# Transformer layers with gated FFNs and stick-breaking, forgetting and memory attention

A Trainium2 kernel in Tile, and a series of changes to it. Each change is traced through the code, then its result is given.

Each layer runs a gated feed-forward block, a mixing block and a second feed-forward block over 512 tokens of width 1024, with residual rows in the four tiles of `hT`. The mixing block merges three attention branches: memory heads, `stick_head` and `fox_head`. Most matrix products use high and low F32R parts of their operands and accumulate in eight one-bank PSUM tiles, four tagged "mm" and four tagged "z". `Queue` holds projection and weight jobs that `weave` interleaves with the attention generators, while `BUFS` sets SBUF slots per tag and `RINGS` bounds the fetches ahead. Tile derives the semaphores from the tiles that instructions share; `keep_in_program_order` and `in_order` additionally fix parts of the schedule.

## The inputs

The reference program's inputs, by name, type and shape:

~~~text
x: float32 [1, 512, 1024]
mem: float32 [1, 256, 1024]
ffn1_pre_g: float32 [2, 1024]
ffn1_post_g: float32 [2, 1024]
ffn1_w_gate: float32 [2, 1024, 2816]
ffn1_w_up: float32 [2, 1024, 2816]
ffn1_w_down: float32 [2, 2816, 1024]
mix_pre_g: float32 [2, 1024]
mix_post_g: float32 [2, 1024]
w_in: float32 [2, 1024, 3592]
b_forget: float32 [2, 8]
mem_norm_g: float32 [1024]
w_mem_kv: float32 [2, 1024, 1024]
w_gate: float32 [2, 1024, 3072]
b_gate: float32 [2, 3072]
w_br_sb: float32 [2, 512, 1024]
w_br_fox: float32 [2, 512, 1024]
w_br_mem: float32 [2, 512, 1024]
w_out: float32 [2, 1024, 1024]
ffn2_pre_g: float32 [2, 1024]
ffn2_post_g: float32 [2, 1024]
ffn2_w_gate: float32 [2, 1024, 2816]
ffn2_w_up: float32 [2, 1024, 2816]
ffn2_w_down: float32 [2, 2816, 1024]
~~~

## The kernel

This version passes the check below. Parts that the changes do not touch are left out, as marked.

~~~python
import itertools
from contextlib import ExitStack, contextmanager
import concourse.bass as bass
import concourse.tile as tile
from concourse import mybir
from concourse.masks import make_identity
from concourse._compat import with_exitstack
F32 = mybir.dt.float32
F32R = mybir.dt.float32r
BF16 = mybir.dt.bfloat16
AF = mybir.ActivationFunctionType
ALU = mybir.AluOpType
AX = mybir.AxisListType
PSUM = bass.MemoryType.PSUM
P = 128
EPS = 1e-6
@with_exitstack
def kernel_body(
    ctx: ExitStack,
    tc: tile.TileContext,
    x: bass.AP,
    mem: bass.AP,
# ... lines 23 to 45 left out
):
    nc = tc.nc
    _, S, D = x.shape
    M = mem.shape[1]
    L = w_in.shape[0]
    NT = S // P
    ND = D // P
    MT = M // P
    HD = 64
    NP = 4
    NH = 8
    HEAD_ROWS = ((slice(0, HD), slice(HD, P), 0), (slice(HD, P), slice(0, HD), 1))
    NMH = 4
    NF = 22
    FC = 8
    NC = 2
    TRI = (0, 512, 896, 1152)
    TRIW = 1280
    QLO = (0, 128, 256, 256)
    cst = ctx.enter_context(tc.tile_pool(name="cst", bufs=1))
    sb = ctx.enter_context(tc.tile_pool(name="sb", bufs=1))
    ps = ctx.enter_context(tc.tile_pool(name="ps", bufs=1, space=PSUM))
    nc.scalar.preload_act_table_set("natural_log_exp_and_others")
    ident = cst.tile([P, P], F32, name="ident")
    make_identity(nc, ident)
    ident16 = cst.tile([P, P], BF16, name="ident16")
    eps_t = cst.tile([P, 1], F32, name="eps_t")
    nc.vector.memset(eps_t[:], D * EPS)
    one_t = cst.tile([P, 1], F32, name="one_t")
    nc.vector.memset(one_t[:], 1.0)
    causal16 = cst.tile([P, P], BF16, name="causal16")
    sel = cst.tile([104, NH], F32, name="sel")
    def tmp(name):
        return sb.tile([P, S], F32, tag="f32t", bufs=5, name=name)
    BUFS = {"u": 2, "v": 6, "q": 2, "k": 2, "o": 8, "tri": 2, "raw": 2, "rs": 1, "cs": 1, "wh": 4, "wl": 4, "f": 4}
    def stile(shape, tag, name, dt=F32R):
        return sb.tile(shape, dt, tag=tag, bufs=BUFS[tag], name=name)
    def blk(tag, name):
        return stile([P, 2, S], tag, name)
    def pbank(tag, name):
        return ps.tile([P, S], F32, tag=tag, bufs=4, name=name)
    gain_srcs = (ffn1_pre_g, ffn1_post_g, mix_pre_g, mix_post_g, ffn2_pre_g, ffn2_post_g)
    memg = cst.tile([P, ND], F32, name="memg")
    nbgate = cst.tile([P, L, 3 * ND], F32, name="nbgate")
    bfor = cst.tile([NH, L], F32, name="bfor")
    def vectors():
        vecs, n = tmp("vecs"), L * 3 * ND
        nc.gpsimd.dma_start(vecs[0:ND, 0:P], mem_norm_g.rearrange("(d p) -> d p", p=P))
        nc.gpsimd.dma_start(vecs[0:n, P:2 * P], b_gate.rearrange("l (d p) -> (l d) p", p=P))
        yield 0.0
        pt = pbank("z", "vecs_t")
        nc.tensor.transpose(pt[:, 0:ND], vecs[0:ND, 0:P], ident[0:ND, 0:ND])
        nc.tensor.transpose(pt[:, P:P + n], vecs[0:n, P:2 * P], ident[0:n, 0:n])
        nc.scalar.copy(memg[:], pt[:, 0:ND])
        nc.scalar.mul(nbgate[:].rearrange("p l d -> p (l d)"), pt[:, P:P + n], -1.0)
        yield 0.2
    def gain_row(i, l, tag, name):
        t = stile([P, D], tag, name, F32)
        nc.sync.dma_start(t[:], gain_srcs[i][l:l + 1, :].broadcast_to([P, D]))
        return t
    def more_constants():
        later = tc.keep_in_program_order
        later(nc.vector.tensor_copy(ident16[:], ident[:]))
        t0 = tmp("c0")
        later(nc.vector.memset(t0[:, :P], 0.0))
        nc.gpsimd.affine_select(out=t0[:, 256:256 + P], in_=t0[:, :P], pattern=[[-1, P]], compare_op=ALU.is_ge,
                                fill=-1e30, base=0, channel_multiplier=1)
        later(nc.vector.tensor_copy(causal16[:], t0[:, 256:256 + P]))
        t1 = tmp("c1")
        later(nc.vector.memset(t1[:104, :8], 0.0))
        for c in (0, 32, 64, 96):
            later(nc.vector.tensor_scalar(t1[c:c + 8, :8], ident[c:c + 8, c:c + 8], -1.0, None, ALU.mult))
        later(nc.vector.tensor_copy(sel[:], t1[:104, :8]))
        with nc.allow_non_contiguous_dma(reason="small vectors"):
            nc.gpsimd.dma_start(bfor[:], b_forget.rearrange("l h -> h l"))
    @contextmanager
    def in_order(*engines):
# ... lines 123 to 125 left out
        traced = nc.cur_bb.bb.instructions
        at = next(k for k in reversed(range(len(traced))) if traced[k] is mark or traced[k].name == mark.name) + 1
        nosync = mybir.DependencyInfo(mybir.DependencyClass.NoSync, mybir.DependencyReason.DATA)
        for e in engines:
            prev = next((i for i in reversed(traced[:at]) if i.engine == e.engine), None)
            for i in traced[at:]:
                if i.engine == e.engine:
                    if prev is not None:
                        tc.add_manual_dep(i, prev.name, nosync, reason="in_order")
                    prev = i
    HALVES = (slice(0, S // 2), slice(S // 2, S))
    FULL = slice(0, S)
    def split(h_ap, l_ap, src, scale=None, later=False):
        if scale is None:
            both = [nc.scalar.copy(h_ap, src)]
            make = lambda: nc.vector.tensor_tensor(l_ap, src, h_ap.bitcast(F32), ALU.subtract)
        else:
            both = [nc.scalar.activation(h_ap, src, AF.Copy, scale=scale)]
            make = lambda: nc.vector.scalar_tensor_tensor(l_ap, src, scale, h_ap.bitcast(F32), ALU.mult, ALU.subtract)
        if later:
            return make
        both.append(make())
        if Q.pinned:
            for ins in both:
                tc.keep_in_program_order(ins)
    def log1p_exp(t, z, bias=0.0):
        nc.scalar.activation(t, z, AF.Exp, bias=bias)
        nc.vector.tensor_scalar(t, t, 2.0 ** 62, None, ALU.min)
        nc.scalar.activation(t, t, AF.Ln, bias=one_t[:t.shape[0]])
    def sigmoid_neg(t, z, bias):
        log1p_exp(t, z, bias=bias)
        nc.vector.scalar_tensor_tensor(t, z, bias, t, ALU.add, ALU.max)
        nc.scalar.activation(t, t, AF.Exp, scale=-1.0)
    def mm3(pt, lh, ll, rh, rl, start, stop, free=False):
        nc.tensor.matmul(pt, lh, rh, start=start, stop=False, skip_group_check=free)
        nc.tensor.matmul(pt, lh, rl, start=False, stop=False, skip_group_check=free)
        nc.tensor.matmul(pt, ll, rh, start=False, stop=stop, skip_group_check=free)
# ... lines 163 to 173 left out
    def quad_act(ts):
        return lambda k, c=FULL: (ts[k // 4][:, k % 4, 0, c], ts[k // 4][:, k % 4, 1, c])
    def list_act(ts):
        return lambda k, c=FULL: (ts[k][:, 0, c], ts[k][:, 1, c])
    PE_US = 1 / 2370.0
    class Unit:
        def __init__(self, src, k0, nk, c0, ncol, name, scale=None):
            self.tags, self.place = ("wh", "wl"), "raw"
            self.src, self.k0, self.nk, self.c0, self.ncol, self.name, self.scale = src, k0, nk, c0, ncol, name, scale
            self.h = self.raw = None
        def waits(self):
            return self.raw is None and self.h is None
# ... lines 186 to 192 left out
        def load(self):
            if self.h is not None:
                return
            self.fetch()
            self.split_from(self.raw[:])
            self.loaded()
        def loaded(self):
            self.raw = None
            Q.took(self.place, -1)
            Q.fetch_ahead()
        def split_from(self, raw, **how):
            shape = [P, self.nk, self.ncol]
            if isinstance(self.tags, str):
                both = stile([P, 2] + shape[1:], self.tags, "w_" + self.name)
                self.h, self.l = both[:, 0], both[:, 1]
            else:
                self.h = stile(shape, self.tags[0], "wh_" + self.name)[:]
                self.l = stile(shape, self.tags[1], "wl_" + self.name)[:]
            return split(self.h, self.l, raw, scale=self.scale, **how)
    class BlockUnit(Unit):
        BLOCKS = ((0, 0), (1, 0), (0, 0), (1, 1), (1, 1), (0, 0), (1, 0))
        def __init__(self, n, src, rows, k0, nk, ncol, keep, name, place="raw"):
            super().__init__(src, k0, nk, 0, ncol, name)
            self.n, self.rows, self.keep, self.fetched, self.place = n, rows, keep, False, place
        def waits(self):
            return not self.fetched
        def block(self, dst, b):
            r = (b[0] * self.rows + self.k0) * P
            return nc.sync.dma_start(dst, self.src[r:r + self.nk * P, b[1] * self.ncol:(b[1] + 1) * self.ncol]
                                     .rearrange("(k p) c -> p k c", p=P))
        def fetch(self):
            if self.fetched:
                return
            self.fetched = True
            if self.n == 2:
                tc.keep_in_program_order(self.block(self.keep.get(self.k0), (0, 1)))
            Q.took(self.place, 1)
            self.raw = stile([P, self.nk, self.ncol], self.place, "raw_" + self.name, F32)
            self.block(self.raw[:], self.BLOCKS[self.n])
        def load(self):
            if self.h is not None:
                return
            self.fetch()
            src = raw = self.raw[:]
            if self.n in (2, 3, 5, 6):
                t = self.keep.get(self.k0)
                src = raw if self.n == 5 else t
                a, b = (t, raw) if self.n in (2, 5) else (raw, t)
                ins = nc.vector.tensor_tensor(src, a, b, ALU.subtract)
                if Q.pinned:
                    tc.keep_in_program_order(ins)
            self.split_from(src)
            self.loaded()
    class Keep:
        def __init__(self, make):
            self.make, self.got = make, {}
        def get(self, *key):
            if key not in self.got:
                self.got[key] = self.make(*key)
            return self.got[key]
    def wpair(src, ktiles, c0, name, scale=None):
        return [Unit(src, k, min(4, ktiles - k), c0, 256, f"{name}_{k}", scale) for k in range(0, ktiles, 4)]
    RINGS = {"raw": BUFS["raw"], "o": 0}
    class Queue:
        AHEAD = 4
        def __init__(self):
            self.jobs, self.at, self.gen, self.hold = [], 0, None, False
            self.chains, self.t = [], 0.0
            self.fetched = {place: 0 for place in RINGS}
            self.pinned = False
            self.since = 0.0
        def add(self, units, run, ready=None):
            self.jobs.append((units, run, ready))
            return len(self.jobs)
# ... lines 267 to 285 left out
        def load_ahead(self, n=AHEAD):
            ahead, i = 0, self.at + 1
            while i < len(self.jobs) and ahead < n:
                for un in self.jobs[i][0]:
                    un.load()
                    ahead += 1
                i += 1
            self.hold = False
# ... lines 294 to 301 left out
        def fetch_ahead(self):
            for units, _, _ in self.jobs[self.at:]:
                for un in units:
                    if un.waits():
                        if un.place in RINGS and self.fetched[un.place] == RINGS[un.place]:
                            return
                        un.fetch()
        def took(self, place, n):
            if place in RINGS:
                self.fetched[place] += n
        def until(self, n):
            while self.at < n and self.step(n) is not None:
                pass
        def past(self, n, us_, limit):
            self.until(n)
            while self.at == n and self.since < us_ and self.step(limit) is not None:
                pass
        def spawn(self, chain):
            self.chains.append([self.t, chain])
        def weave(self, chain, limit, must=0):
            self.chains, self.t = [], 0.0
            if chain is not None:
                self.spawn(chain)
            while self.chains or self.at < must:
                c = min(self.chains, key=lambda c: c[0]) if self.chains else None
                if c is not None and c[0] <= self.t:
                    kind, us_ = next(c[1], (None, 0.0))
                    if kind is None:
                        self.chains.remove(c)
                    elif kind == "pe":
                        self.t += us_
                    else:
                        c[0] = self.t + us_
                    continue
                dt = self.step(limit)
                if dt is not None:
                    self.t += dt
                else:
                    assert self.chains or self.at >= must
                    self.t = max([self.t] + [min(c[0] for c in self.chains)] if self.chains else [self.t])
    Q = Queue()
    hT = []
    hsave = nc.dram_tensor("hsave", (NT, P, D), F32, kind="Internal").ap()
    HF = (slice(0, S), slice(S, D))
    FULL_D = slice(0, D)
    def new_h(name):
        hT[:] = [stile([P, D], "o", f"h{name}_{t}", F32) for t in range(NT)]
    assert D == 32 * 32
    RS = -16.0
# ... lines 351 to 362 left out
    class Sub:
        def __init__(self, name, g_post, g_pre, half, tag, slack=0.0):
            self.slack = slack
            self.name, self.g_post, self.g_pre, self.half, self.tag = name, g_post, g_pre, half, tag
            self.done, self.us = set(), []
        def ready(self, tiles):
            return lambda: self.done.issuperset(tiles)
        def begin(self):
            self.fs = [stile([P, D], "f", f"f{self.name}_{t}", F32) for t in range(NT)]
        def gains(self, quick=False):
# ... lines 373 to 386 left out
            self.sf, self.sh = ([sb.tile([P, 6], F32, tag="ns" + x, bufs=NT, name=f"n{x}{self.name}_{t}")
                                 for t in range(NT)] for x in "fh")
        def squared(self, src, st, a, junk):
            nc.scalar.activation(junk, src, AF.Square, accum_out=st[:, a:a + 1])
        def scaled(self, dst, src, hf):
            c = RS * (0.5 if self.half else 1.0)
            nc.vector.scalar_tensor_tensor(dst, src, c, self.gp[:, HF[hf]], ALU.mult, ALU.mult)
        def alloc(self):
            if not self.us:
                self.us = [stile([P, 4, 2, S], "u", f"us_{self.name}_{i}") for i in range(2)]
        def result(self, t, hf, src):
            sq = tmp(f"sq{self.name}_{t}_{hf}")
            self.squared(src, self.sf[t], hf, sq[:])
            self.scaled(self.fs[t][:, HF[hf]], src, hf)
# ... lines 401 to 410 left out
        def normed(self, t, parts=(FULL_D,)):
            r = rstd(self.sh[t], 0)
            for c in parts:
                nc.vector.scalar_tensor_tensor(self.fs[t][:, c], hT[t][:, c], r, self.gq[:, c], ALU.mult, ALU.mult)
# ... lines 415 to 433 left out
    W_H, W_U = 4.8, (8.0, 7.0, 6.5, 6.5)
    NG = 2
    ORDER = (0, 2, 1, 3, 4, 5, 6)
    SUM = (0, 1, 2, 0, 2, 0, 0)
    TO = ((0, 0), (0, 0), (1, 1), (0, 1), (0, 1), (1, 1), (1, 0))
    park = [nc.dram_tensor(f"park{i}", (NT, P, D), F32, kind="Internal").ap() for i in range(2 * L)]
    def ffn(l, src, wg, wu, wd, dst, name, spare, parked, plan, aside=None):
# ... lines 441 to 445 left out
        def hidden_rows(i):
            if i not in hr:
                hr[i] = stile([P, FC // 2, S], ("k", "tri")[i // 2], f"hr{name}_{i}", F32)
            return hr[i]
        def hidden(f, pg, pu):
            s = tmp(f"s{name}_{f}")
            nc.scalar.activation(s[:], pg[:], AF.Silu)
            if f < f0:
                nc.vector.tensor_tensor(hidden_rows(2 * f // FC)[:, f % (FC // 2)], pu[:], s[:], ALU.mult)
                return
            nc.vector.tensor_tensor(s[:], pu[:], s[:], ALU.mult)
            hid[f] = blk(tags[f - f0], f"hid{name}_{f}")
            split(hid[f][:, 0], hid[f][:, 1], s[:])
            if f == NF - 1:
                tc.keep_in_program_order(nc.scalar.preload_act_table_set("natural_log_exp_and_others"))
        def halved(f, ug, uu, half):
            if half == 0:
                st["p"] = [pbank("mm", f"p{x}{name}_{f + m}") for x in "gu" for m in range(2)]
            else:
                leave()
                Q.hold, Q.pinned = False, True
                Q.load_ahead()
                Q.pinned = False
            c = HALVES[half]
            for uns, pts in ((ug, st["p"][:2]), (uu, st["p"][2:])):
                for low in (False, True):
                    for un in uns:
                        for k, (m, pt) in itertools.product(range(un.nk), enumerate(pts)):
                            kk, cols = un.k0 + k, slice(m * P, (m + 1) * P)
                            wh, wl = un.h[:, k, cols], un.l[:, k, cols]
                            ah, al = act(kk, c)
                            if low:
                                nc.tensor.matmul(pt[:, c], wh, al, start=False, stop=False, skip_group_check=True)
                                nc.tensor.matmul(pt[:, c], wl, ah, start=False, stop=kk == ND - 1, skip_group_check=True)
                            else:
                                nc.tensor.matmul(pt[:, c], wh, ah, start=kk == 0 and half == 0, stop=False, skip_group_check=True)
                            yield (1 + low) * S // 2 * PE_US
            if half == 1:
                for m in range(2):
                    hidden(f + m, st["p"][m], st["p"][2 + m])
        def leave():
            if parked is not None:
                for t in range(NT):
                    nc.sync.dma_start(parked[t], hT[t][:])
            RINGS["o"] = 4
            Q.fetch_ahead()
        def back():
            RINGS["o"] = 0
            new_h(f"f{name}")
            for t in range(NT):
                if parked is not None:
                    nc.sync.dma_start(hT[t][:], parked[t])
                else:
                    nc.sync.dma_start(hT[t][:], x[0, t * P:(t + 1) * P, :])
        def gates(f, ug, ms=range(2)):
            if ms[0] == 0:
                st[f] = [pbank("mm", f"pg{name}_{f + m}") for m in range(2)]
            for m in ms:
                yield from gemm(st[f][m][:], ug, m, act)
        def ups(f, uu, ms=range(2)):
            for m in ms:
                pu = pbank("mm", f"pu{name}_{f + m}")
                yield from gemm(pu[:], uu, m, act)
                hidden(f + m, st[f][m], pu)
        def block(i, j, part):
            return src.us[j][:, :, part, HALVES[i]]
        def sums():
            whole = lambda nm: stile([P, 4, S // 2], "f", nm + name, F32)[:]
            tt = nc.vector.tensor_tensor
            def fp32(i, j):
                t = whole(f"x{i}{j}")
                tt(t, block(i, j, 0).bitcast(F32), block(i, j, 1).bitcast(F32), ALU.add)
                return t
            def pair(n, t):
                h, l = (stile([P, 4, S // 2], "o" if n == 4 else "v", f"u{x}{name}_{n}")[:] for x in "hl")
                split(h, l, t)
                st["u", n] = h, l
            x21 = fp32(1, 0)
            yield
            s = fp32(1, 1)
            yield
            tt(s, x21, s, ALU.add)
            yield
            pair(2, s)
            x11 = fp32(0, 0)
            yield "S1"
            tt(s, s, x11, ALU.subtract)
            pair(3, s)
            yield "S2"
            tt(x11, x11, x21, ALU.subtract)
            tt(s, block(0, 1, 0).bitcast(F32), s, ALU.subtract)
            yield "S3"
            tt(s, s, block(0, 1, 1).bitcast(F32), ALU.add)
# ... lines 539 to 541 left out
        def beside(gen, steps, every):
            for i, us_ in enumerate(gen):
                if i % every == every - 1:
                    next(steps, None)
                yield us_
        def in_product(n):
            if n in (0, 1, 6):
                i, j = ((0, 0), (0, 1), None, None, None, None, (1, 1))[n]
                return [block(i, j, part) for part in range(2)]
            return st["u", n]
# ... lines 552 to 606 left out
        def down_from(t, hf, pt):
            nc.scalar.copy(pt, dst.fs[t][:, HF[hf]])
# ... lines 609 to 668 left out
        def plain(f):
            ug = wpair(wg[l], ND, f * P, f"g{name}_{f}")
            uu = wpair(wu[l], ND, f * P, f"u{name}_{f}")
            return ug, uu
# ... lines 673 to 713 left out
    def down(w, ktiles, act, name, dst, marks, before, begun=None):
        PAIRS = ((0, 1), (2, 3))
# ... lines 716 to 740 left out
        def first():
            for un in uns[1] + marks["next"][0]:
                un.load()
            before()
            dst.gains()
            yield from tiles(uns[0], 0, PAIRS[0])
        def second():
            again = iter(uns[2])
            yield from tiles(uns[1], 1, PAIRS[1], lambda: next(again).load())
# ... lines 750 to 757 left out
    mem_rstd = cst.tile([P, MT, 2], F32, name="mem_rstd")
# ... lines 759 to 795 left out
    def mem_kv(l, mn, ks, vs):
        mact = lambda k: (mn[0][:, k], mn[1][:, k])
        def keys(c, un):
# ... lines 799 to 803 left out
            ks.append(kt)
        def values(c, un):
            vt = stile([P, 2, MT, 256], "v", f"mv{l}_{c}")
            pt = yield from vproj(un, mact, range(MT), f"pmv{l}_{c}")
            split(vt[:, 0].rearrange("p t c -> p (t c)"), vt[:, 1].rearrange("p t c -> p (t c)"), pt[:])
            vs.append(vt)
# ... lines 810 to 829 left out
    def tri_tile(name):
        t = stile([P, 1 + 2 * TRIW // P, P], "tri", name)
        nc.gpsimd.memset(t[:, 0].bitcast(F32), 0.0)
        return t
    def tri_part(t, part, kt, lo=0):
        n = (1 + part) * TRIW // P if kt == NT - 1 else 1 + part * TRIW // P + TRI[kt] // P
        if lo:
            return t[:, 0:n + 1:n]
        return t[:, n:n + NT - kt]
    def attend(pv, j, vts, pj, tri, ot, name):
        r, rl, _ = HEAD_ROWS[j]
        for kt in range(NT):
            lo = QLO[kt]
            v = vts[kt // 2][:, 2 * (kt % 2) + pj, 2 * j:2 * j + 2, :].rearrange("p e c -> p (e c)")
            for part in range(2):
                nc.tensor.matmul(pv[:, lo:], v, tri_part(tri, part, kt, kt * P - lo), start=(kt == 0 and part == 0),
                                 stop=(kt == NT - 1 and part == 1), skip_group_check=True)
        s = tmp("s" + name)
        nc.scalar.copy(s[r], pv[rl])
        nc.vector.tensor_tensor(s[r], pv[r], s[r], ALU.add)
        split(ot[r, 0], ot[r, 1], s[r])
    def transposed(ptile, name):
        tri = tri_tile("pt" + name)
        for kt in range(NT):
            pt = pbank("z", f"pt{name}_{kt}")
            for i in range(kt, NT):
                nc.tensor.transpose(pt[:, i * P:(i + 1) * P], ptile[i][:, kt * P:(kt + 1) * P], ident[:])
            split(tri_part(tri, 0, kt), tri_part(tri, 1, kt), pt[:, kt * P:].rearrange("p (a b) -> p a b", b=P))
        return tri
    CUT = NT * P + P
    def cuts(name):
        t = stile([P, CUT], "rs", "cut" + name, F32)
        nc.gpsimd.memset(t[:], 1.0)
        for c, before in ((CUT - 2 * P, 1), (CUT - P, 0)):
            o = t[:, c - before:c + P]
            nc.gpsimd.affine_select(out=o, in_=o, pattern=[[-1, P + before]], compare_op=ALU.not_equal, fill=0.0,
                                    base=before - 1, channel_multiplier=1)
        return t
    def stick_head(q, k, vts, pj, j, cut, ot, name):
        ptile = {}
        for rows in ((3,), (2,), (1, 0)):
            pz = pbank("z", f"z{name}_{rows[0]}")
            w0 = (rows[0] + 1) * P
            for i in rows:
                o = pz[:, (rows[0] - i) * 2 * P:][:, :max((i + 1) * P, 2 * P)]
                for kk in (j, 2 + j):
                    nc.tensor.matmul(o, q[:, j, i * P:(i + 1) * P], k[:, kk, :o.shape[1]], start=(i == rows[0] and kk == j),
                                     stop=(kk == 2 + j), skip_group_check=True)
            w = w0 + (len(rows) - 1) * P
            zr, t = pz[:, :w], tmp(f"t{name}_{rows[0]}")
            nc.scalar.activation(t[:, :w], zr, AF.Abs)
            nc.scalar.activation(t[:, :w], t[:, :w], AF.Exp, scale=-1.0)
            nc.scalar.activation(t[:, :w], t[:, :w], AF.Ln, bias=one_t[:])
            nc.vector.scalar_tensor_tensor(t[:, :w], zr, 0.0, t[:, :w], ALU.max, ALU.add)
            if len(rows) > 1:
                nc.vector.memset(t[:, w0 - 1:w0], 1e30)
            c1 = CUT if len(rows) > 1 else CUT - P
            back, fac = t[:, w - 1::-1], cut[:, c1 - w:c1][:, ::-1]
            nc.vector.tensor_tensor_scan(back, fac, back, 1e30, ALU.mult, ALU.add)
            nc.vector.tensor_tensor(t[:, :w], zr, t[:, :w], ALU.subtract)
            nc.scalar.activation(t[:, :w], t[:, :w], AF.Exp)
            for i in rows:
                c = (rows[0] - i) * 2 * P
                ptile[i] = t[:, c:c + (i + 1) * P]
        yield ("pe", 1.4)
        yield ("wait", W_SB0)
        wt = transposed(ptile, name)
        yield ("pe", 1.1)
        yield ("wait", W_SB1)
        attend(pbank("mm", "pv" + name), j, vts, pj, wt, ot, name)
        yield ("pe", 1.2)
    def fox_pre(q, k, j, hd, cs, name):
        r, ro, _ = HEAD_ROWS[j]
        rs_ = slice(ro.start, min(ro.stop, 104))
        qk = stile([P, 2, S], "rs", "qk" + name)
        nc.gpsimd.tensor_copy(qk[r, 0], q[r, j])
        nc.gpsimd.tensor_copy(qk[r, 1], k[r, 2])
        nc.gpsimd.memset(qk[ro, 0].bitcast(F32), 1.0)
        nc.vector.tensor_scalar(qk[rs_, 1], cs[rs_].bitcast(F32), sel[rs_, hd:hd + 1], None, ALU.mult)
        return qk
    def fox_head(q, k, vts, pj, j, qk, ot, name, ahead):
        rc = slice(0, 104 if j == 0 else P)
        ptile = {}
        pzs = [pbank("z", f"z{name}_{i}") for i in range(NT)]
        for i, pz in enumerate(pzs):
            nc.tensor.matmul(pz[:, i * P:(i + 1) * P], ident16[:], causal16, start=True, stop=False,
                             skip_group_check=True)
        for i in reversed(range(NT)):
            pz = pzs[i]
            w = (i + 1) * P
            wp = max(w, 256)
            qs = slice(i * P, (i + 1) * P)
            nc.tensor.matmul(pz[:, :wp], q[:, j, qs], k[:, j, :wp], start=False, stop=False, skip_group_check=True)
            nc.tensor.matmul(pz[:, :wp], qk[rc, 0, qs], qk[rc, 1, :wp], start=False, stop=True, skip_group_check=True)
            st = sb.tile([P, 2], F32, tag="st", bufs=8, name=f"st{name}_{i}")
            nc.vector.tensor_reduce(st[:, 0:1], pz[:, :w], AX.X, ALU.max, negate=True)
            p = tmp(f"p{name}_{i}")
            nc.scalar.activation(p[:, :w], pz[:, :w], AF.Exp, bias=st[:, 0:1], accum_out=st[:, 1:2])
            nc.vector.reciprocal(st[:, 1:2], st[:, 1:2])
            nc.vector.tensor_scalar(p[:, :w], p[:, :w], st[:, 1:2], None, ALU.mult)
            ptile[i] = p
        yield ("pe", 1.5)
        yield ("wait", W_FX0)
        tri = transposed(ptile, name)
        yield ("pe", 1.1)
        yield ("wait", W_FX1)
        ahead()
        attend(pbank("mm", "pv" + name), j, vts, pj, tri, ot, name)
        yield ("pe", 1.2)
    def mem_head(q, ks, vs, hd, ot, name, begun):
        scale = P ** -0.5
        pts = []
        for i2 in range(NT // 2):
# ... lines 943 to 949 left out
            st = sb.tile([P, 4], F32, tag="st4", bufs=4, name=f"st{name}_{i2}")
# ... lines 951 to 966 left out
        for kt in range(MT):
            pt = pbank("z", f"pt{name}_{kt}")
            for i in range(NT):
                a = (i % 2) * M + kt * P
                nc.tensor.transpose(pt[:, i * P:(i + 1) * P], pts[i // 2][:, a:a + P], ident[:])
            c = slice(kt * S, (kt + 1) * S)
            split(tri[:, 0, c], tri[:, 1, c], pt[:])
        yield ("pe", 0.9)
        yield ("wait", W_MM1)
        pv = pbank("mm", "pv" + name)
        for kt in range(MT):
            c = slice(kt * S, (kt + 1) * S)
            vc = slice((hd % 2) * P, (hd % 2 + 1) * P)
            v = vs[hd // 2]
            mm3(pv[:], v[:, 0, kt, vc], v[:, 1, kt, vc], tri[:, 0, c], tri[:, 1, c], kt == 0, kt == MT - 1)
        split(ot[:, 0], ot[:, 1], pv[:])
        yield ("pe", 1.3)
    W_SB0, W_SB1 = 11.0, 4.7
    W_FX0, W_FX1 = 6.0, 4.2
    W_MM0, W_MM1 = 6.0, 6.0
    W_K = 4.0
    FOX = (2, 3, 0, 1)
    def forget_cumsum(l, fl, holder):
        pt = pbank("mm", f"pfl{l}")
        for t in range(NT):
            nc.tensor.transpose(pt[:NH, t * P:(t + 1) * P], fl[:, t], ident[:])
        yield 0.3
        a, b, y = tmp(f"fa{l}")[:NH], tmp(f"fb{l}")[:NH], bfor[:, l:l + 1]
        nc.scalar.activation(a, pt[:NH], AF.Abs, bias=y)
        nc.scalar.activation(a, a, AF.Exp, scale=-1.0)
        nc.scalar.activation(a, a, AF.Ln, bias=one_t[:NH])
        nc.vector.tensor_scalar(b, pt[:NH], y, 0.0, ALU.add, ALU.min)
        nc.vector.tensor_tensor_scan(b, b, a, 0.0, ALU.add, ALU.subtract)
        cs = stile([P, S], "cs", f"cs{l}")
        nc.gpsimd.memset(cs[:].bitcast(F32), 0.0)
        nc.scalar.copy(cs[0:NH], b)
        nc.vector.tensor_tensor(cs[32:32 + NH], b, cs[0:NH].bitcast(F32), ALU.subtract)
        for c in (0, 32):
            nc.gpsimd.tensor_copy(cs[64 + c:64 + c + NH], cs[c:c + NH])
        holder["cs"] = cs
    def mixing(l, src, ks, vs, rest, dst):
        act = lambda k, c=FULL: quad_act(src.us)(k, c)
        st, marks = {}, {}
        def q_mem(c, un):
            for m in range(2):
                i = 2 * c + m
                pt = pbank("mm", f"pqm{l}_{i}")
                yield from gemm(pt[:], un, m, act)
                qm = blk("qk"[m], f"qm{l}_{i}")
                split(qm[:, 0], qm[:, 1], pt[:])
                st.setdefault("qm", []).append(qm)
        def v_gates(br, c, un):
            st["fl"] = sb.tile([P, NT, NH], F32, tag="fl", bufs=1, name=f"fl{l}")
            for t in range(NT):
                if t % 2 == 0:
                    vt = stile([P, 4, 4, HD], "v", f"v{l}_{br}_{c}_{t // 2}")
                    st.setdefault(("v", br, c), []).append(vt)
                pt = pbank("mm", f"pv{l}_{br}_{c}_{t}")
                for un1 in un:
                    for k in range(un1.nk):
                        kk = un1.k0 + k
                        ah, al = act(kk, slice(t * P, (t + 1) * P))
                        mm3(pt[:, :un1.ncol], ah, al, un1.h[:, k], un1.l[:, k], kk == 0, kk == ND - 1)
# ... lines 1030 to 1034 left out
        def v_half(br, c, un):
            for i in range(NT // 2):
# ... lines 1037 to 1039 left out
                split(vt[:, :, 0:4:3, :], vt[:, :, 1:3, :], pt[:].rearrange("p (a e c) -> p a e c", a=4, e=2))
        def proj(key, un, scale):
            nm = f"{key[0]}{l}_{key[1]}_{key[2]}"
            pt = pbank("mm", "p" + nm)
# ... lines 1044 to 1066 left out
        def project(br, p):
            base = br * 1536
            marks["before", br, p] = len(Q.jobs)
            for x, off, scale in (("q", 0, 0.125), ("k", 512, None)):
                un1 = Unit(w_in[l], 0, ND, base + off + p * P, P, f"{x}{l}_{br}_{p}")
                marks[br, p] = Q.add([un1], lambda x=x, un1=un1, scale=scale: proj((x, br, p), un1, scale))
                if (br, p, x) == (1, FOX[0], "q"):
                    Q.add([], lambda: forget_cumsum(l, st["fl"], st))
        def merge(br, w_br, dp, apart=False):
            ug = wpair(w_gate[l], ND, br * D + dp * 256, f"wg{l}_{br}_{dp}", scale=-1.0)
            ub = wpair(w_br[l], NP, dp * 256, f"wb{l}_{br}_{dp}")
            gate = {}
            def sigmoid(m):
                d = 2 * dp + m
                nm = f"{l}_{br}_{d}"
                pg = pbank("mm", "pg" + nm)
                yield from gemm(pg[:], ug, m, act)
                gate[m] = tmp("ga" + nm)
                sigmoid_neg(gate[m][:], pg[:], nbgate[:, l, br * ND + d:br * ND + d + 1])
            def run():
# ... lines 1087 to 1089 left out
                for m in range(2):
# ... lines 1091 to 1094 left out
                    a = gate[m]
                    pb = pbank("mm", "pb" + nm)
                    yield from gemm(pb[:], ub, m, list_act(st["o", br]))
                    md = st["merged"][d // 2][:, d % 2]
                    if br == 2:
                        nc.vector.tensor_tensor(md, a[:], pb[:], ALU.mult)
                    else:
                        nc.vector.tensor_tensor(a[:], a[:], pb[:], ALU.mult)
                        nc.vector.tensor_tensor(md, md, a[:], ALU.add)
                    if br == 1:
                        mt = blk("v" if d < 4 else "qk"[d % 2], f"ms{l}_{d}")
                        split(mt[:, 0], mt[:, 1], md)
                        st["ms"].append(mt)
            if not apart:
                return Q.add(ug + ub, run)
            marks["gates", br] = Q.add(ug, lambda: (us_ for m in range(2) for us_ in sigmoid(m)))
            return Q.add(ub, run)
        marks["values"] = rest()
        for c in range(2):
            un = wpair(w_in[l], ND, 3080 + c * 256, f"qm{l}_{c}")
            marks["qm", c] = Q.add(un, lambda c=c, un=un: q_mem(c, un), src.ready(range(NT)) if c == 0 else None)
        marks["first"] = marks["qm", 0]
        heads = [(0, p) for p in range(NP)] + [(1, p) for p in FOX]
        project(*heads[0])
        project_v(*heads[0])
        marks[heads[0]] = len(Q.jobs)
        for i, (br, _) in enumerate(heads):
            if i + 1 < len(heads):
                project(*heads[i + 1])
            if br == 0:
                merge(2, w_br_mem, i)
            else:
                merge(0, w_br_sb, i - NP, apart=i == NP)
            if i % 2 == 0 and i + 2 < len(heads):
                project_v(*heads[i + 2])
        for dp in range(ND // 2):
            merge(1, w_br_fox, dp, apart=dp == 0)
        limits = [marks["before", *h] for h in heads[2:]] + 3 * [marks["gates", 1]]
        limits = [[min(n, marks["gates", 0]) if i < NP else n for n in limits[i:i + 2]] for i in range(len(heads))]
        def reload():
            dst.begin()
            new_h(f"m{l}")
            for i in range(NT):
                nc.sync.dma_start(hT[i][:], hsave[i])
        down(w_out[l], ND, lambda k, c=FULL: list_act(st["ms"])(k, c), f"wo{l}", dst, marks, reload)
        def run():
# ... lines 1141 to 1144 left out
            def mems():
                def head(i):
                    Q.until(marks["qm", i // 2])
                    return mem_head(st["qm"][i], ks, vs, i, st["o", 2][i], f"m{l}_{i}",
                                    lambda: Q.until(marks["values"]))
                def part(g):
                    for kind, us_ in g:
                        yield (kind, us_)
                        if kind == "wait":
                            return
                gen = head(0)
                yield from part(gen)
                for i in range(NMH):
                    if i + 1 < NMH:
                        following = head(i + 1)
                        yield from ((k_, u_) for k_, u_ in part(following) if k_ == "pe")
                    for kind, us_ in gen:
                        if kind == "wait" and i + 1 == NMH:
                            Q.past(marks[0, 0], W_K, marks[0, 1])
                            begun[0, 0] = stick(0, 0)
                            yield next(begun[0, 0])
                        yield kind, us_
                    gen = following
            def stick(p, j):
                return stick_head(st["q", 0, p], st["k", 0, p], st["v", 0, p // 2], p % 2, j, st["cut"], st["o", 0][p],
                                  f"s{l}_{p}_{j}")
            def pre(at, j):
                if j == 2:
                    at, j = at + 1, 0
                p = FOX[at] if at < NP else None
                if (p, j) not in fx and ("k", 1, p) in st:
                    fx[p, j] = fox_pre(st["q", 1, p], st["k", 1, p], j, 2 * p + j, st["cs"], f"{l}_{p}_{j}")
            def fox(at, j):
                pre(at, j)
                p = FOX[at]
                return fox_head(st["q", 1, p], st["k", 1, p], st["v", 1, p // 2], p % 2, j, fx[p, j], st["o", 1][p],
                                f"f{l}_{p}_{j}", lambda: pre(at, j + 1))
            begun, fx = {}, {}
            st["cut"] = cuts(f"{l}")
            st["o", 0] = [blk("o", f"o{l}_0_{p}") for p in range(NP)]
            Q.weave(mems(), marks[0, 1])
            for p in range(NP):
                Q.past(marks[0, p], W_K, limits[p][0])
                for j in range(2):
                    Q.weave(begun.pop((p, j), None) or stick(p, j), limits[p][j])
            st["o", 1] = [blk("o", f"o{l}_1_{p}") for p in range(NP)]
            for at, p in enumerate(FOX):
                Q.past(marks[1, p], W_K, limits[NP + at][0])
                for j in range(2):
# ... lines 1194 to 1197 left out
    LAYERS = range(L)
    kvs = [([], []) for _ in LAYERS]
    subs = [Sub("x", None, (0, 0), False, "k")]
    for l in LAYERS:
        subs.append(Sub(f"a{l}", (1, l), (2, l), True, "k", 4.0))
        subs.append(Sub(f"b{l}", (3, l), (4, l), False, "v"))
        subs.append(Sub(f"c{l}", (5, l), (0, l + 1) if l < L - 1 else None, True, "k"))
    def warm(n):
        for _ in range(n):
            tc.keep_in_program_order(nc.tensor.matmul(wps[:], wsb[:, 0:P], wsb[:, 0:S], start=True, stop=True))
# ... lines 1208 to 1235 left out
        def stats(t):
            sub.squared(hT[t][:], sub.sh[t], 0, sub.fs[t][:])
            return rstd(sub.sh[t], 0)
        def scaled(t, hf, r):
            nc.vector.scalar_tensor_tensor(sub.fs[t][:, HF[hf]], hT[t][:, HF[hf]], r, sub.spread[hf][:], ALU.mult, ALU.mult)
# ... lines 1241 to 1276 left out
    PLAN = 7 * [("G", 0)] + [("m", 0)] + 7 * [("U", 0)] + 7 * [("G", 1)] + 6 * [("U", 1)] + [("a", 0), ("U", 1)]
# ... lines 1278 to 1282 left out
    PLAN += list(downs)
    def boundary(before, must, limit):
        Q.until(before["late"])
        Q.weave(None, limit, must)
# ... lines 1287 to 1309 left out
_INS = ['x', 'mem', 'ffn1_pre_g', 'ffn1_post_g', 'ffn1_w_gate', 'ffn1_w_up', 'ffn1_w_down',
# ... lines 1311 to 1313 left out
def kernel(**inputs):
# ... lines 1315 to 1319 left out
    for name in _INS:
        a = _np.ascontiguousarray(inputs[name])
        arrays[f"in_{name}_dram"] = a
        args.append(nc.dram_tensor(f"in_{name}_dram", a.shape, mybir.dt.from_np(a.dtype), kind="ExternalInput").ap())
    args.append(nc.dram_tensor("out_0_dram", (1, 512, 1024), F32, kind="ExternalOutput").ap())
# ... lines 1325 to 1329 left out
~~~

## The check

Each version is built for the chip and then run in the instruction-level simulator with its race detector on. The run must end, and the outputs must be finite and agree with the reference within bounds. A version can fail by a data race (a PSUM bank conflict among them), a semaphore race, a deadlock, NaN or inf, wrong values, a read of memory that it has not written, or a refusal by the build. The simulator fills memory that was never written with NaN and refuses most reads of bytes that still belong to an earlier tile. Tile gives a tile its slot at its first write; tiles of one tag take their slots in the order in which the code first writes them, while other ready work may be reordered; a deadlock over slots is found when the kernel is built.

## Change 1, to the kernel above

This one passes the check and is taken as given; a later change starts from it.

~~~diff
--- before.py
+++ after.py
@@ -73,7 +73,8 @@
     nc.vector.memset(eps_t[:], D * EPS)
     one_t = cst.tile([P, 1], F32, name="one_t")
     nc.vector.memset(one_t[:], 1.0)
-    causal16 = cst.tile([P, P], BF16, name="causal16")
+    masks16 = cst.tile([P, P + 1], BF16, name="masks16")
+    causal16, strict16 = masks16[:, 0:P], masks16[:, 1:P + 1]
     sel = cst.tile([104, NH], F32, name="sel")
     def tmp(name):
         return sb.tile([P, S], F32, tag="f32t", bufs=5, name=name)
@@ -107,10 +108,10 @@
         later = tc.keep_in_program_order
         later(nc.vector.tensor_copy(ident16[:], ident[:]))
         t0 = tmp("c0")
-        later(nc.vector.memset(t0[:, :P], 0.0))
-        nc.gpsimd.affine_select(out=t0[:, 256:256 + P], in_=t0[:, :P], pattern=[[-1, P]], compare_op=ALU.is_ge,
+        later(nc.vector.memset(t0[:, :P + 1], 0.0))
+        nc.gpsimd.affine_select(out=t0[:, 256:257 + P], in_=t0[:, :P + 1], pattern=[[-1, P + 1]], compare_op=ALU.is_ge,
                                 fill=-1e30, base=0, channel_multiplier=1)
-        later(nc.vector.tensor_copy(causal16[:], t0[:, 256:256 + P]))
+        later(nc.vector.tensor_copy(masks16[:], t0[:, 256:257 + P]))
         t1 = tmp("c1")
         later(nc.vector.memset(t1[:104, :8], 0.0))
         for c in (0, 32, 64, 96):
@@ -856,42 +857,31 @@
                 nc.tensor.transpose(pt[:, i * P:(i + 1) * P], ptile[i][:, kt * P:(kt + 1) * P], ident[:])
             split(tri_part(tri, 0, kt), tri_part(tri, 1, kt), pt[:, kt * P:].rearrange("p (a b) -> p a b", b=P))
         return tri
-    CUT = NT * P + P
-    def cuts(name):
-        t = stile([P, CUT], "rs", "cut" + name, F32)
-        nc.gpsimd.memset(t[:], 1.0)
-        for c, before in ((CUT - 2 * P, 1), (CUT - P, 0)):
-            o = t[:, c - before:c + P]
-            nc.gpsimd.affine_select(out=o, in_=o, pattern=[[-1, P + before]], compare_op=ALU.not_equal, fill=0.0,
-                                    base=before - 1, channel_multiplier=1)
-        return t
-    def stick_head(q, k, vts, pj, j, cut, ot, name):
+    def stick_head(q, k, vts, pj, j, ot, name):
         ptile = {}
-        for rows in ((3,), (2,), (1, 0)):
-            pz = pbank("z", f"z{name}_{rows[0]}")
-            w0 = (rows[0] + 1) * P
-            for i in rows:
-                o = pz[:, (rows[0] - i) * 2 * P:][:, :max((i + 1) * P, 2 * P)]
-                for kk in (j, 2 + j):
-                    nc.tensor.matmul(o, q[:, j, i * P:(i + 1) * P], k[:, kk, :o.shape[1]], start=(i == rows[0] and kk == j),
-                                     stop=(kk == 2 + j), skip_group_check=True)
-            w = w0 + (len(rows) - 1) * P
-            zr, t = pz[:, :w], tmp(f"t{name}_{rows[0]}")
+        pzs = [pbank("z", f"z{name}_{i}") for i in range(NT)]
+        for i, pz in enumerate(pzs):
+            nc.tensor.matmul(pz[:, i * P:(i + 1) * P], ident16[:], strict16, start=True, stop=False,
+                             skip_group_check=True)
+        for i in reversed(range(NT)):
+            pz = pzs[i]
+            w = (i + 1) * P
+            wp = max(w, 256)
+            qs = slice(i * P, (i + 1) * P)
+            for kk in (j, 2 + j):
+                nc.tensor.matmul(pz[:, :wp], q[:, j, qs], k[:, kk, :wp], start=False, stop=(kk == 2 + j),
+                                 skip_group_check=True)
+            zr, t = pz[:, :w], tmp(f"t{name}_{i}")
             nc.scalar.activation(t[:, :w], zr, AF.Abs)
             nc.scalar.activation(t[:, :w], t[:, :w], AF.Exp, scale=-1.0)
             nc.scalar.activation(t[:, :w], t[:, :w], AF.Ln, bias=one_t[:])
             nc.vector.scalar_tensor_tensor(t[:, :w], zr, 0.0, t[:, :w], ALU.max, ALU.add)
-            if len(rows) > 1:
-                nc.vector.memset(t[:, w0 - 1:w0], 1e30)
-            c1 = CUT if len(rows) > 1 else CUT - P
-            back, fac = t[:, w - 1::-1], cut[:, c1 - w:c1][:, ::-1]
-            nc.vector.tensor_tensor_scan(back, fac, back, 1e30, ALU.mult, ALU.add)
+            back = t[:, w - 1::-1]
+            nc.vector.tensor_tensor_scan(back, one_t[:].broadcast_to([P, w]), back, 0.0, ALU.mult, ALU.add)
             nc.vector.tensor_tensor(t[:, :w], zr, t[:, :w], ALU.subtract)
             nc.scalar.activation(t[:, :w], t[:, :w], AF.Exp)
-            for i in rows:
-                c = (rows[0] - i) * 2 * P
-                ptile[i] = t[:, c:c + (i + 1) * P]
-        yield ("pe", 1.4)
+            ptile[i] = t
+        yield ("pe", 1.5)
         yield ("wait", W_SB0)
         wt = transposed(ptile, name)
         yield ("pe", 1.1)
@@ -1109,10 +1099,11 @@
                 return Q.add(ug + ub, run)
             marks["gates", br] = Q.add(ug, lambda: (us_ for m in range(2) for us_ in sigmoid(m)))
             return Q.add(ub, run)
-        marks["values"] = rest()
         for c in range(2):
             un = wpair(w_in[l], ND, 3080 + c * 256, f"qm{l}_{c}")
             marks["qm", c] = Q.add(un, lambda c=c, un=un: q_mem(c, un), src.ready(range(NT)) if c == 0 else None)
+            if c == 0:
+                marks["values"] = rest()
         marks["first"] = marks["qm", 0]
         heads = [(0, p) for p in range(NP)] + [(1, p) for p in FOX]
         project(*heads[0])
@@ -1166,8 +1157,7 @@
                         yield kind, us_
                     gen = following
             def stick(p, j):
-                return stick_head(st["q", 0, p], st["k", 0, p], st["v", 0, p // 2], p % 2, j, st["cut"], st["o", 0][p],
-                                  f"s{l}_{p}_{j}")
+                return stick_head(st["q", 0, p], st["k", 0, p], st["v", 0, p // 2], p % 2, j, st["o", 0][p], f"s{l}_{p}_{j}")
             def pre(at, j):
                 if j == 2:
                     at, j = at + 1, 0
@@ -1180,7 +1170,6 @@
                 return fox_head(st["q", 1, p], st["k", 1, p], st["v", 1, p // 2], p % 2, j, fx[p, j], st["o", 1][p],
                                 f"f{l}_{p}_{j}", lambda: pre(at, j + 1))
             begun, fx = {}, {}
-            st["cut"] = cuts(f"{l}")
             st["o", 0] = [blk("o", f"o{l}_0_{p}") for p in range(NP)]
             Q.weave(mems(), marks[0, 1])
             for p in range(NP):
~~~

## Change 2, on top of change 1

~~~diff
--- before.py
+++ after.py
@@ -981,18 +981,16 @@
         for t in range(NT):
             nc.tensor.transpose(pt[:NH, t * P:(t + 1) * P], fl[:, t], ident[:])
         yield 0.3
-        a, b, y = tmp(f"fa{l}")[:NH], tmp(f"fb{l}")[:NH], bfor[:, l:l + 1]
-        nc.scalar.activation(a, pt[:NH], AF.Abs, bias=y)
-        nc.scalar.activation(a, a, AF.Exp, scale=-1.0)
-        nc.scalar.activation(a, a, AF.Ln, bias=one_t[:NH])
-        nc.vector.tensor_scalar(b, pt[:NH], y, 0.0, ALU.add, ALU.min)
-        nc.vector.tensor_tensor_scan(b, b, a, 0.0, ALU.add, ALU.subtract)
+        a, b = tmp(f"fa{l}")[:NH], tmp(f"fb{l}")[:NH]
+        nc.vector.tensor_scalar(b, pt[:NH], bfor[:, l:l + 1], -1.0, ALU.add, ALU.mult)
+        log1p_exp(a, b)
+        nc.vector.tensor_tensor(a, b, a, ALU.max)
+        nc.vector.tensor_tensor_scan(b, one_t[:NH].broadcast_to([NH, S]), a, 0.0, ALU.mult, ALU.subtract)
         cs = stile([P, S], "cs", f"cs{l}")
         nc.gpsimd.memset(cs[:].bitcast(F32), 0.0)
-        nc.scalar.copy(cs[0:NH], b)
-        nc.vector.tensor_tensor(cs[32:32 + NH], b, cs[0:NH].bitcast(F32), ALU.subtract)
-        for c in (0, 32):
-            nc.gpsimd.tensor_copy(cs[64 + c:64 + c + NH], cs[c:c + NH])
+        for c in (0, 64):
+            nc.scalar.copy(cs[c:c + NH], b)
+            nc.vector.tensor_tensor(cs[c + 32:c + 32 + NH], b, cs[0:NH].bitcast(F32), ALU.subtract)
         holder["cs"] = cs
     def mixing(l, src, ks, vs, rest, dst):
         act = lambda k, c=FULL: quad_act(src.us)(k, c)
~~~

The change rewrites `forget_cumsum` to build the log-sigmoid from `log1p_exp` and a max, scans it against a broadcast `one_t`, and fills the upper rows of `cs` directly from `b`. Two things are to be checked: whether the scan yields the same running sum, sign included, and whether rows 64 and 96 of `cs` receive the same high and low parts as rows 0 and 32.

Write u for the projected gate plus its bias in `bfor`. The first `tensor_scalar` leaves -u in `b`. `log1p_exp(a, b)` takes Exp(-u), caps it at 2^62 and takes Ln with bias 1; `ALU.max` with `b` returns -u where the cap cut in, and there log(1 + e^-u) equals -u in fp32. So `a` holds -log sigmoid(u). The scan forms 1·state - `a` from 0.0, where the version it starts from formed (min(u, 0) + state) - log(1 + e^-|u|). Each step adds log sigmoid(u) in both, with the same sign. The scan reads `one_t`, set to 1.0, and `a`, so overwriting `b` loses nothing.

In `cs`, the memset zeroes all 128 rows first. Trip c = 0 puts the rounded copy in rows 0–7 and `b` minus that copy in rows 32–39. Trip c = 64 copies the same `b` to rows 64–71 and again subtracts `cs[0:NH]`, giving rows 96–103 the same remainder. Both subtraction inputs start at partition 0, one quadrant. `fox_pre` reads rows 64:104 or 0:64, each holding one high and one low block among zeros.

Verdict: it passes the check.

Result: the version passed the check.

## Change 3, on top of change 2

~~~diff
--- before.py
+++ after.py
@@ -108,10 +108,10 @@
         later = tc.keep_in_program_order
         later(nc.vector.tensor_copy(ident16[:], ident[:]))
         t0 = tmp("c0")
-        later(nc.vector.memset(t0[:, :P + 1], 0.0))
-        nc.gpsimd.affine_select(out=t0[:, 256:257 + P], in_=t0[:, :P + 1], pattern=[[-1, P + 1]], compare_op=ALU.is_ge,
+        later(nc.vector.memset(t0[:, :P], 0.0))
+        nc.gpsimd.affine_select(out=t0[:, 256:256 + P], in_=t0[:, :P], pattern=[[-1, P]], compare_op=ALU.is_ge,
                                 fill=-1e30, base=0, channel_multiplier=1)
-        later(nc.vector.tensor_copy(masks16[:], t0[:, 256:257 + P]))
+        later(nc.vector.tensor_copy(causal16[:], t0[:, 256:256 + P]))
         t1 = tmp("c1")
         later(nc.vector.memset(t1[:104, :8], 0.0))
         for c in (0, 32, 64, 96):
~~~

The change narrows the mask construction in `more_constants` to `P` columns and copies the result into `causal16` rather than the whole of `masks16`. Two things are to be checked: whether `causal16`, a slice of `masks16`, still receives the full causal mask that `fox_head` reads, and whether every column that `stick_head` reads through `strict16` is written.

`causal16` is `masks16[:, 0:P]`, columns 0 to 127. The memset clears 128 columns of `t0`, `affine_select` keeps 0 where p - c >= 0 and fills -1e30 elsewhere over 128 columns, and `tensor_copy` moves columns 256 to 383 of `t0` into `causal16`. Every column that `fox_head` streams through `causal16` is therefore written, with the causal values.

`masks16` has P + 1 = 129 columns, and `strict16` is columns 1 to 128. In the version it starts from, the copy wrote all 129. Now the one write stops at column 127, and column 128 has no writer. `stick_head` seeds each of its four banks with `nc.tensor.matmul(pz[:, i * P:(i + 1) * P], ident16[:], strict16, start=True, stop=False,`, which streams all 128 columns of `strict16`, the last being column 128 of `masks16`. The first such matmul reads memory that was never written.

A chip is harmed too: the last key of each diagonal block needs -1e30 in all 128 rows and would get leftover bytes.

Verdict: it reads memory that it has not written, or goes out of bounds.

Result: the version read memory that it had not written, or went out of bounds.

~~~text
RuntimeError: Attempt to read data for sbuf tensor masks16_75 (id: 10) accessed memory that's partially uninitialized
~~~

## Change 4, to the kernel above

~~~diff
--- before.py
+++ after.py
@@ -73,7 +73,8 @@
     nc.vector.memset(eps_t[:], D * EPS)
     one_t = cst.tile([P, 1], F32, name="one_t")
     nc.vector.memset(one_t[:], 1.0)
-    causal16 = cst.tile([P, P], BF16, name="causal16")
+    masks16 = cst.tile([P, P + 1], BF16, name="masks16")
+    causal16, strict16 = masks16[:, 0:P], masks16[:, 1:P + 1]
     sel = cst.tile([104, NH], F32, name="sel")
     def tmp(name):
         return sb.tile([P, S], F32, tag="f32t", bufs=5, name=name)
@@ -107,10 +108,10 @@
         later = tc.keep_in_program_order
         later(nc.vector.tensor_copy(ident16[:], ident[:]))
         t0 = tmp("c0")
-        later(nc.vector.memset(t0[:, :P], 0.0))
-        nc.gpsimd.affine_select(out=t0[:, 256:256 + P], in_=t0[:, :P], pattern=[[-1, P]], compare_op=ALU.is_ge,
+        later(nc.vector.memset(t0[:, :P + 1], 0.0))
+        nc.gpsimd.affine_select(out=t0[:, 256:257 + P], in_=t0[:, :P + 1], pattern=[[-1, P + 1]], compare_op=ALU.is_ge,
                                 fill=-1e30, base=0, channel_multiplier=1)
-        later(nc.vector.tensor_copy(causal16[:], t0[:, 256:256 + P]))
+        later(nc.vector.tensor_copy(masks16[:], t0[:, 256:257 + P]))
         t1 = tmp("c1")
         later(nc.vector.memset(t1[:104, :8], 0.0))
         for c in (0, 32, 64, 96):
@@ -238,9 +239,7 @@
                 t = self.keep.get(self.k0)
                 src = raw if self.n == 5 else t
                 a, b = (t, raw) if self.n in (2, 5) else (raw, t)
-                ins = nc.vector.tensor_tensor(src, a, b, ALU.subtract)
-                if Q.pinned:
-                    tc.keep_in_program_order(ins)
+                nc.vector.tensor_tensor(src, a, b, ALU.subtract)
             self.split_from(src)
             self.loaded()
     class Keep:
@@ -462,7 +461,6 @@
             if half == 0:
                 st["p"] = [pbank("mm", f"p{x}{name}_{f + m}") for x in "gu" for m in range(2)]
             else:
-                leave()
                 Q.hold, Q.pinned = False, True
                 Q.load_ahead()
                 Q.pinned = False
~~~

The change builds the mask as the wider `masks16` with two slices, removes the program-order pin from the subtraction in `BlockUnit.load`, and removes the `leave()` call from `halved`. Two things are to be checked: whether the unpinned subtraction stays ordered against the fetches and splits that share its tiles, and whether `parked` holds the rows of `hT` when `back()` reads it.

In `BlockUnit.load`, `fetch` writes `raw` by DMA, and the keep tile too when `n` is 2. The subtraction reads `raw` and the keep tile and writes `src`; `split_from(src)` reads `src`. Each step shares a tile with the next, so Tile's read-after-write tracking orders them with semaphores, and `raw` keeps its slot until its last reader. The pin fixed only a place in the schedule. The mask writes cover all 129 columns of `masks16`, so `causal16` is complete.

`parked`, where it is not `None`, is one of the `park` DRAM tensors of kind "Internal", which no input fills. Its printed writer is `nc.sync.dma_start(parked[t], hT[t][:])` in `leave()`, four stores, and the line removed from `halved` is the printed call of `leave()`. `back()` then replaces the four `hT` tiles with new ones and, where `parked is not None`, loads each with `nc.sync.dma_start(hT[t][:], parked[t])`. No store precedes these loads, so the whole [128, 1024] slices that they read are NaN and the residual rows are lost. An ffn without `parked` reloads `x` instead. On a chip the loads would bring stale HBM bytes.

Verdict: it produces NaN or inf.

Result: the version produced NaN or inf.

~~~text
NonfiniteError: park1 has 131072 nan elements, 100%
~~~
